# A change to a kernel

A Trainium2 kernel in raw Bass. Each change is traced through the code before it is run; then its result is given, and at the end why.

## The inputs

From the reference program:

~~~python
D_MODEL = 1024
BATCH = 1
SEQ = 512
DEPTH = 1
GRID_W = 64
MEM_LEN = 256
N_BRANCHES = 3
RET_HEADS = 4
RET_QK_DIM = 128
RET_V_DIM = 256
RET_CHUNK = 128
ROPE_BASE = 10000.0
NA_HEADS = 8
NA_HEAD_DIM = 64
NA_ROWS = 8
NA_COLS = 16
XA_HEADS = 4
XA_HEAD_DIM = 128
MOE_GROUPS = 4
MOE_EXPERTS_PER_GROUP = 4
MOE_TOP_K = 2
MOE_D_FF = 512
RMS_EPS = 1e-6
GN_EPS = 1e-5
RET_QK_WIDTH = RET_HEADS * RET_QK_DIM
RET_V_WIDTH = RET_HEADS * RET_V_DIM
NA_WIDTH = NA_HEADS * NA_HEAD_DIM
XA_WIDTH = XA_HEADS * XA_HEAD_DIM
IN_SPLITS = (RET_QK_WIDTH, RET_QK_WIDTH, RET_V_WIDTH, RET_V_WIDTH, NA_WIDTH, NA_WIDTH, NA_WIDTH, XA_WIDTH, N_BRANCHES * D_MODEL)
IN_WIDTH = 2 * RET_QK_WIDTH + 2 * RET_V_WIDTH + 3 * NA_WIDTH + XA_WIDTH + N_BRANCHES * D_MODEL
DEPTH_2 = 2
CTX_LEN = 256
ROPE_THETA = 10000.0
EPS = 1e-6
Q_BLOCK = 128
MLA_HEADS = 4
MLA_Q_RANK = 256
MLA_KV_RANK = 128
MLA_NOPE = 64
MLA_ROPE = 32
MLA_V = 64
DIFF_HEADS = 4
DIFF_QK = 32
DIFF_V = 2 * DIFF_QK
GQA_HEADS = 8
def setup_inputs(seed=0):
    out = dict(first_inputs(seed))
    for name, value in second_inputs(seed + 1).items():
        if name != "x":
            out[name + "_2"] = value
    return out
def setup_inputs(seed=0):
    import zlib
    import numpy as np
    out = dict(_drawn_inputs(seed))
    spreads = {}
    factors = {'ret_norm_gain': 14.223,
     'na_rpb': 12.648,
     'g_mem': 8.0,
     'b_router_group': 26.715,
     'b_router_expert': 22.706,
     'g_final': 2.79,
     'g_attn_pre_2': 3.048,
     'g_mla_q_2': 8.0,
     'g_mla_kv_2': 6.485,
     'lambda_q2_2': 4.429,
     'lambda_k2_2': 7.562,
     'g_diff_sub_2': 24.024,
     'g_gqa_q_2': 8.0,
     'g_gqa_k_2': 8.0,
     'g_ffn_post_2': 2.897,
     'g_ffn': 5.349,
     'g_attn_post_2': 4.95,
     'lambda_q1_2': 8.0,
     'lambda_k1_2': 8.0}
    for name, (base, spread) in spreads.items():
        noise = np.random.default_rng([zlib.crc32(name.encode()), seed]).standard_normal(out[name].shape)
        drawn = base * np.exp(spread * noise) if base else spread * noise
        out[name] = jnp.asarray(drawn.astype(out[name].dtype))
    for name, factor in factors.items():
        out[name] = (out[name] * factor).astype(out[name].dtype)
    return out
~~~

## The kernel

This version passes the check below. Parts that the changes do not touch are left out, as marked.

~~~python
import math
from contextlib import ExitStack, contextmanager
import numpy as np
import concourse.bass as bass
from concourse import mybir
P = 128
D = 1024
KT = D // P
SEQ = 512
# ... lines 10 to 15 stand in the diff
BLOCKS = 16
CHUNK = BLOCKS * P
RING = 3
RET_HEADS, NA_HEADS, XA_HEADS = 4, 8, 4
GRID_W, GRID_H, WIN = 64, 8, 32
# ... lines 21 to 26 stand in the diff
RPB_RUN = 7 * 31 + WIN + 16
DIFFS = SEQ + 3 * P
BIG = 1e30
ARENA = 25184
ADA_TILES = LAYERS * 48
ADA_STEP = ADA_TILES // (3 * KT)
MOE_FIRST = 96
GROUPS, IN_GROUP = 4, EXPERTS // 4
# ... lines 35 to 40 stand in the diff
    items = [("g_mix", 8), ("ret_gain", 8), ("g_mem", 8), ("g_ffn", 8), ("g_final", 8), ("decay", 8),
             ("router_bias", 80), ("c", 16), ("b_ada", 2 * ADA_TILES)]
    for l in range(LAYERS):
        items += [(f"{n}{l}", w) for n, w in (
            ("attn_pre", 8), ("attn_post", 8), ("mla_q", 2), ("mla_kv", 1), ("diff_sub", 1), ("gqa_q", 1),
            ("gqa_k", 1), ("ffn_pre", 8), ("ffn_post", 8), ("lambda", 4))]
# ... lines 47 to 51 left out
    at, out = 0, {}
# ... lines 53 to 58 left out
class Signal:
    def __init__(self, nc, ctx, name, known):
        self.name, self.sem = name, ctx.enter_context(nc.semaphore(name))
        self.n, self.points, self.new, self.known = 0, {}, [], known.get(name)
    def on(self, *key, also=None):
        self.n += 1
        for k in (key, also):
            if k is not None:
                assert k not in self.points, k
                self.points[k] = (self.n, 0, 1)
                self.new.append(k)
        return self.sem, 1
    def at(self, *key, i=None):
        if self.known is None:
            return self.sem, 1
        first, step, trips = self.known[key]
        if i is None:
            return self.sem, first + step * (trips - 1)
        return self.sem, i * step + first
@contextmanager
def repeated(engine, trips, signals):
    start = [s.n for s in signals]
    for s in signals:
        s.new = []
    with engine.Fori(0, trips) as i:
        yield i
    for s, n0 in zip(signals, start):
        step = s.n - n0
        for k in s.new:
            s.points[k] = (s.points[k][0], step, trips)
        s.n = n0 + step * trips
class Chunks:
    def __init__(self):
        self.block = 0
def program(nc, ins, out, known):
    PAR, n_par = param_layout()
    CON, n_con = const_layout()
    stream = ins["stream"]
    n_chunks = stream.shape[0]
    with ExitStack() as ctx:
        def sb(name, *shape):
            return ctx.enter_context(nc.sbuf_tensor(name, [P, *shape], F32))
        def sem(name):
# ... lines 102 to 107 stand in the diff
        par = sb("par", n_par)
        con = sb("con", n_con)
        w_router = sb("w_router", KT, 20)
        mods = sb("mods", ADA_TILES, 2)
        silu_c = sb("silu_c", KT, 2)
        cols = sb("cols", 64)
# ... lines 114 to 120 stand in the diff
            return par[:, a:a + w]
        def cc(name):
            a, w = CON[name]
            return con[:, a:a + w]
        def area(offset, *dims):
            n = int(np.prod(dims))
            assert offset + n <= ARENA, (offset, dims)
            v = arena[:, offset:offset + n]
            if len(dims) == 2:
                v = v.rearrange("p (a b) -> p a b", a=dims[0])
            if len(dims) == 3:
                v = v.rearrange("p (a b c) -> p a b c", a=dims[0], b=dims[1])
            return v
# ... lines 134 to 161 left out
        diff_q, diff_k = area(6144, 2, ALL), area(7680, 2, ALL)
        gqa_q, gqa_k = area(9216, 4, ALL), area(12288, ALL)
        val = area(13056, 6, 640)
        prob = work[:, :, :].rearrange("p a b -> p (a b)")[:, 3072:3072 + 3 * ALL].rearrange("p (a b) -> p a b", a=3)
        prob_t = area(16896, 2, 6, SEQ)
        q_low, kv_low, k_pe = area(16896, 2, ALL), area(18432, ALL), area(19200, ALL)
        w_small = area(19968, 2 * 384 + 512)
        trig = area(23040, 4, SEQ)
# ... lines 170 to 177 stand in the diff
            R[name] = route[:, at:at + 4 * w].rearrange("p (t n) -> p t n", t=4)
            at += 4 * w
        for name, w in (("gm", 4), ("best", 4), ("gw", 4), ("em", 4), ("n", 4), ("units", 4), ("slot", 4), ("from", 8),
                        ("over", 4 * UNITS), ("ug", UNITS), ("w", 4 * UNITS)):
# ... lines 182 to 184 left out
        signals = {}
# ... lines 186 to 189 left out
        loaded = [sem(f"chunk_loaded{r}") for r in range(RING)]
        inputs_loaded = sem("inputs_loaded")
        context_loaded = sem("context_loaded")
        slots_loaded = sem("slots_loaded")
        late_loaded = sem("late_loaded")
        stored = sem("stored")
        streamed, summed, scored = signal("pe", "streamed"), signal("pe", "summed"), signal("pe", "scored")
# ... lines 197 to 202 stand in the diff
        ends = {}
        known_ends = known.get("ends")
        seen = {}
        def stage(name, e, wait=True):
# ... lines 207 to 209 left out
            ends[(name, n)] = [s.n for s in signals[name]]
            if known_ends is None or not wait:
                return
            for other in ("pe", "act", "dve"):
                for s, value in zip(signals[other], known_ends[(other, n)]):
                    if value > before[1].get(s.name, 0):
                        e.wait_ge(s.sem, value)
                        before[1][s.name] = value
        block = ctx.enter_context(nc.Block())
        @block.sync
        def _(sp):
            for dst, src in ((x[:, :, 0:SEQ], ins["xT"]), (x[:, :, SEQ:ALL], ins["memT"]), (par[:], ins["par"]),
                             (con[:], ins["con"]), (trig128, ins["trig128"]), (dist, ins["dist"]),
                             (rpb, ins["rpb"]), (w_router[:], ins["w_router"])):
                sp.dma_start(dst, src).then_inc(inputs_loaded, 16)
            def load(n, source, i=None):
                sp.dma_start(ring[:, n % RING], source).then_inc(loaded[n % RING], 16)
            for n in range(MOE_FIRST):
                if n >= RING:
                    sp.wait_ge(*streamed.at("chunk", n - RING))
# ... lines 230 to 232 left out
            sp.wait_ge(*small.at("unit groups"))
            group = sp.value_load(unit_group[0:1, 0:1], min_val=0, max_val=GROUPS - 1)
            for j in range(UNIT_CHUNKS):
                n = MOE_FIRST + j
                sp.wait_ge(*(streamed.at("chunk", n - RING, i=0) if j >= RING else streamed.at("chunk", n - RING)))
                load(n, unit_chunk(group, j))
            with sp.Fori(1, UNITS) as i:
                group = sp.value_load(unit_group[0:1, bass.ds(i, 1)], min_val=0, max_val=GROUPS - 1)
                for j in range(UNIT_CHUNKS):
                    n = MOE_FIRST + j
                    if j >= RING:
                        sp.wait_ge(*streamed.at("chunk", n - RING, i=i))
                    else:
                        sp.wait_ge(*streamed.at("chunk", n + UNIT_CHUNKS - RING, i=i - 1))
# ... lines 247 to 256 stand in the diff
            sp.wait_ge(stored, 16)
        @block.gpsimd
        def _(pool):
            pool.wait_ge(*normed.at("norm_mem done"))
            nc.gpsimd.dma_start(x[:, :, SEQ:ALL], ins["ctxT"]).then_inc(context_loaded, 16)
            pool.wait_ge(*normed.at("norm_moe", 0, "end"))
            nc.gpsimd.dma_start(slot_row, ins["slot_row"]).then_inc(slots_loaded, 16)
# ... lines 264 to 271 stand in the diff
            return [dict(src=[src(k, c0, cn) for k in range(nk)], ones=mean_of, inv=1.0 / n, write=write,
                         piece=(c0, cn), parts=parts) for c0, cn in pieces]
        def slots(jobs):
            at, user, out_ = 0, {}, []
            for j, job in enumerate(jobs):
                own = []
# ... lines 278 to 284 left out
        def norm_pe(pe, tag, jobs, square_at=None):
            for j, job in enumerate(jobs):
                cn, parts = job["piece"][1], job["parts"]
                if j >= 2:
                    pe.wait_ge(*rooted.at(tag, j - 2))
# ... lines 290 to 296 left out
        def moved_ready(tag, pieces):
            return lambda j, k: moved_at(tag, k * pieces + j)
        def norm_act(act, tag, jobs, ready=None):
            for j in range(len(jobs) + 1):
                if j < len(jobs):
                    job = jobs[j]
                    cn, parts = job["piece"][1], job["parts"]
                    for k, (s, user) in enumerate(slots(jobs)[j]):
                        if user is not None:
                            act.wait_ge(*summed.at(tag, user))
                        if ready and ready(j, k):
                            act.wait_ge(*ready(j, k))
                        nc.scalar.activation(tmp[0:parts, s, 0:cn], job["src"][k], ACT.Square)\
                            .then_inc(*squared.on(tag, j, k))
                if j >= 1:
                    job = jobs[j - 1]
                    cn, parts = job["piece"][1], job["parts"]
                    act.wait_ge(*summed.at(tag, j - 1))
                    if j >= 3:
                        act.wait_ge(*inverted.at(tag, j - 3))
                    nc.scalar.activation(std[0:parts, (j - 1) % 2, 0:cn], ps[0:parts, (j - 1) % 2, 0:cn], ACT.Sqrt,
                                         bias=cols[0:parts, job.get("eps", 0):job.get("eps", 0) + 1],
                                         scale=job["inv"]).then_inc(*rooted.on(tag, j - 1))
# ... lines 320 to 329 left out
        def write_scaled(dst, gain, shift=None, final=None):
            def write(dve, tag, j, piece, r):
# ... lines 332 to 334 left out
                for k in range(nk):
                    key = (tag, j, "end") if k == nk - 1 and not shift else (tag, j, k)
# ... lines 337 to 339 left out
                if shift:
                    for k in range(nk):
                        dve.wait_ge(*normed.at(tag, j, k))
                        nc.vector.tensor_scalar(dst(k, c0, cn), dst(k, c0, cn), shift(k, c0), None, ALU.add)\
                            .then_inc(*normed.on(tag, j, "end" if k == nk - 1 else f"shifted{k}"))
            return write
        def write_residual(gain):
            def write(dve, tag, j, piece, r):
                c0, cn = piece
                job = job_of[tag][j]
                for k in range(KT):
                    nc.vector.scalar_tensor_tensor(out=job["src"][k], in0=job["src"][k], scalar=gain(k, c0), in1=r,
                                                   op0=ALU.mult, op1=ALU.mult).then_inc(*normed.on(tag, j, k))
                for k in range(KT):
                    dve.wait_ge(*normed.at(tag, j, k))
                    nc.vector.tensor_tensor(x[:, k, c0:c0 + cn], x[:, k, c0:c0 + cn], job["src"][k], ALU.add)\
                        .then_inc(*normed.on(tag, j, "end" if k == KT - 1 else f"added{k}"))
            return write
        job_of = {}
        def xs(k, c0, cn):
            return x[:, k, c0:c0 + cn]
        def hs(k, c0, cn):
# ... lines 362 to 372 left out
        def scal(kind, k, c0):
            a = 8 + (kind * 2 + (1 if c0 >= SEQ else 0)) * 8 + k
            return cols[:, a:a + 1]
        def mod(l, which, k, c0):
            return mods[:, l * 48 + which * 8 + k, (1 if c0 >= SEQ else 0):(2 if c0 >= SEQ else 1)]
        for l in range(LAYERS):
            own = BOTH if l < LAYERS - 1 else SEQ_ONLY
            job_of["attn_pre", l] = norm_jobs(xs, KT, BOTH, ones, D, write_scaled(
                hs, lambda k, c0: scal(0, k, c0), lambda k, c0, l=l: mod(l, 0, k, c0)))
# ... lines 382 to 388 stand in the diff
                return q_low[:, k, c0:c0 + cn]
            def kv(k, c0, cn):
                return kv_low[:, c0:c0 + cn]
            jobs = norm_jobs(kv, 1, BOTH, ones, 128, write_scaled(kv, lambda k, c0, l=l: pc(f"mla_kv{l}")))
            jobs += norm_jobs(low, 2, own, ones, 256, write_scaled(low, lambda k, c0, l=l: pc(f"mla_q{l}", k)))
# ... lines 394 to 410 left out
        chunks = Chunks()
        def take(pe, i=None, first=0, count=1):
            b = chunks.block
            n, o = b // BLOCKS, b % BLOCKS
            if o == 0:
                if i is None:
                    pe.wait_ge(loaded[n % RING], 16 * (n // RING + 1))
                else:
                    pe.wait_ge(loaded[n % RING], i * (16 * UNIT_CHUNKS // RING) + 16 * (n // RING + 1))
# ... lines 420 to 423 left out
        def group(pe, key, banks, rhs, K, pieces, out_cols=None, i=None):
            for k in range(K):
                w = take(pe, i)
                for pi, (c0, cn) in enumerate(pieces):
                    mm = pe.matmul(ps[:, banks[pi], 0:cn], w, rhs(k, c0, cn), start=(k == 0), stop=(k == K - 1))
                    last = pi == len(pieces) - 1
                    also = chunk_end() if last else None
                    if k == K - 1:
                        mm.then_inc(*streamed.on(*key, pi, also=also))
                    elif also:
                        mm.then_inc(*streamed.on(*also))
        def after_norm(pe, tag, shifted=False):
            for j in range(max(0, len(job_of[tag]) - 2), len(job_of[tag])):
                pe.wait_ge(*rooted.at(tag, j))
            def ready(k, pi):
                pe.wait_ge(*normed.at(tag, pi, "end" if k == KT - 1 else f"shifted{k}" if shifted else k))
            return ready
        def first_chunk(pe, keys, banks, rhs, pieces, ready):
            w = [[take(pe) for _ in range(KT)] for _ in keys]
            for pi, (c0, cn) in enumerate(pieces):
                for t, key in enumerate(keys):
                    for k in range(KT):
                        if t == 0:
                            ready(k, pi)
                        mm = pe.matmul(ps[:, banks[t][pi], 0:cn], w[t][k], rhs(k, c0, cn), start=(k == 0),
                                       stop=(k == KT - 1))
                    last = pi == len(pieces) - 1 and t == len(keys) - 1
                    mm.then_inc(*streamed.on(*key, pi, also=chunk_end() if last else None))
# ... lines 452 to 459 left out
        def project_pe(pe, tag, ms, K, rhs, pieces_of, ready=None):
            g = 0
            for m in range(ms):
                pieces = pieces_of(m)
# ... lines 464 to 709 left out
        KINDS = [("mla", hd, 96 ** -0.5) for hd in range(MLA_H)] + [("gqa", hd, 64 ** -0.5) for hd in range(GQA_H)] + \
                [("diff", hd, 32 ** -0.5) for hd in range(2 * DIFF_H)]
        def block2_attention(l, on_context):
# ... lines 713 to 715 left out
            def score(u, k0, kn):
                kind, hd, _ = KINDS[u // per_head]
                q, k, _, _ = head_parts(kind, hd)
                a = q0 + (u % per_head) * P
                return q[:, a:a + P], k[:, key0 + k0:key0 + k0 + kn]
            def mix(n):
                _, _, v0, (_, _, half) = head_parts(*KINDS[n][:2])
                o = ps[half * 64:half * 64 + 64, 6 + n % 2, 0:width]
                last = keys // P - 1
# ... lines 725 to 749 left out
        def rope_dve(dve, tag, jobs):
            for j, (a, p0, n, m, c, s) in enumerate(jobs):
# ... lines 752 to 756 left out
                nc.vector.tensor_tensor(t, ps[p0:p0 + n, j % 8, :], s[p0:p0 + n], ALU.mult).then_inc(*roped.on(tag, "sine", j))
                nc.vector.tensor_tensor(a, a, c[p0:p0 + n], ALU.mult).then_inc(*roped.on(tag, "cosine", j))
                dve.wait_ge(*roped.at(tag, "cosine", j))
                nc.vector.tensor_tensor(a, a, t, ALU.add).then_inc(*roped.on(tag, "sum", j))
        def to_tiles(*bufs):
            flat = [b[:, t, :] for b in bufs for t in range(b.shape[1])]
            return lambda m, c0, cn, s: (flat[m][:, c0:c0 + cn], s)
# ... lines 764 to 772 left out
        def in2_pieces(l):
            return lambda m: SEQ_ONLY if m < 8 and l == LAYERS - 1 else BOTH
        plain = {
            "ret_qk": (8, KT, hs, seq_only, to_tiles(ret_q, ret_k)),
            "na_in": (12, KT, hs, seq_only, na_store),
            "xa_k": (4, KT, lambda k, c0, cn: h[:, k, SEQ:ALL], lambda m: [(0, CTX)], to_tiles(xa_k)),
            "xa_q": (4, KT, hs, seq_only, to_tiles(xa_q)),
        }
        for l in range(LAYERS):
# ... lines 782 to 788 stand in the diff
                project_pe(e, tag, ms, K, rhs, pieces_of, ready)
            else:
                project_move(e, which, tag, ms, pieces_of, dst)
# ... lines 792 to 809 left out
        def lifts(l):
            own = BOTH if l < LAYERS - 1 else SEQ_ONLY
# ... lines 812 to 830 left out
        def lift_move(e, which, l):
            jobs = lifts(l)
            for g, (n, cn, _, d) in enumerate(jobs):
# ... lines 834 to 836 left out
                also = ("lift done", l) if g >= len(jobs) - 2 else None
                s = ps[0:n, g % 8, 0:cn]
                if which == 0:
# ... lines 840 to 846 stand in the diff
                stage("pe", pe, wait)
            pe.wait_ge(inputs_loaded, 16 * 8)
            norm_pe(pe, "norm_x", job_of["norm_x"])
            begin(wait=False)
            run_plain(pe, "pe", "ret_qk", after_norm(pe, "norm_x"))
# ... lines 852 to 858 left out
            for hd in range(RET_HEADS):
                for jt in range(4):
                    if hd:
                        pe.wait_ge(*fused.at("decayed", hd - 1, jt))
                    pe.matmul(ps[:, jt, :], ret_k[:, hd, jt * P:(jt + 1) * P], ret_q[:, hd, :], start=True, stop=True)\
                        .then_inc(*scored.on("ret", hd, jt))
                for e in range(2):
                    if hd:
                        pe.wait_ge(*act_moved.at("ret_y", hd - 1, e))
                    for jt in range(4):
                        pe.wait_ge(*fused.at("decayed", hd, jt))
# ... lines 870 to 958 left out
            with repeated(pe, UNITS, signals["pe"]) as i:
# ... lines 960 to 975 left out
                def down(e):
# ... lines 977 to 988 left out
                for e in range(IN_GROUP):
# ... lines 990 to 994 left out
                    if e >= 2:
                        pe.wait_ge(*fused.at("moe", "hid", e - 2, i=i))
                    gate_or_up(e, "up", 2 * (e % 2) + 1)
                    if e == 1:
                        pe.wait_ge(*act_moved.at("moe", "y", i=i - 1))
                        pe.wait_ge(*dve_moved.at("moe", "y", i=i - 1))
# ... lines 1001 to 1019 left out
            for l in range(LAYERS):
                own = BOTH if l < LAYERS - 1 else SEQ_ONLY
# ... lines 1022 to 1028 left out
                if l == LAYERS - 1:
                    for k in range(KT):
                        ready(k, 1)
                run_plain(pe, "pe", ("in2", l), ready)
                begin()
                run_values(pe, "pe", ("diff_v", l))
                begin()
                run_values(pe, "pe", ("gqa_v", l))
# ... lines 1037 to 1043 stand in the diff
                begin()
                for a in attentions[l]:
                    attend_pe(pe, a)
# ... lines 1047 to 1050 left out
                run_plain(pe, "pe", ("out2", l))
                begin()
                norm_pe(pe, ("attn_post", l), job_of["attn_post", l])
# ... lines 1054 to 1071 stand in the diff
            assert chunks.block == (n_chunks + (UNITS - GROUPS) * UNIT_CHUNKS) * BLOCKS
        @block.scalar
        def _(act):
            def begin(wait=True):
                stage("act", act, wait)
            act.wait_ge(inputs_loaded, 16 * 8)
            act.wait_ge(*small.at("epsilons"))
            norm_act(act, "norm_x", job_of["norm_x"])
            begin()
            nc.scalar.activation(silu_c[:].rearrange("p a b -> p (a b)"), pc("c", 0, 16), ACT.Silu).then_inc(*act_moved.on("silu_c"))
            nc.scalar.activation(route[:, 0:8], pc("decay", 0, 8), ACT.Abs).then_inc(*act_moved.on("abs"))
            act.wait_ge(*act_moved.at("abs"))
# ... lines 1084 to 1093 left out
            for hd in range(RET_HEADS):
                act.wait_ge(*fused.at("exponent", hd))
                if hd >= 2:
                    act.wait_ge(*fused.at("decayed", hd - 2, 3))
                nc.scalar.activation(ret_e[:, hd % 2, :], ret_t, ACT.Exp).then_inc(*exped.on("ret", hd))
                for e in range(2):
                    act.wait_ge(*attended.at("ret", hd, e))
                    nc.scalar.activation(ret_y[:, 2 * hd + e, :], ps[:, 4 + e, :], ACT.Copy).then_inc(*act_moved.on("ret_y", hd, e))
# ... lines 1102 to 1105 left out
            for m in range(8):
                act.wait_ge(*streamed.at("ret_gate", m, 0))
                nc.scalar.activation(tmp[:, m, :], ps[:, m, :], ACT.Silu).then_inc(*gated.on("ret_gate", m))
# ... lines 1109 to 1146 left out
            with repeated(act, UNITS, signals["act"]) as i:
                for e in range(IN_GROUP):
# ... lines 1149 to 1152 left out
                    if e >= 1:
                        act.wait_ge(*turned.at("moe", e - 1, i=i))
                        nc.scalar.activation(hid_t[:, (e - 1) % 2].rearrange("p a b -> p (a b)"), ps[:, 4, :], ACT.Copy)\
                            .then_inc(*act_moved.on("moe", "hid_t", e - 1))
                act.wait_ge(*attended.at("gather", "next", 0, i=i))
                nc.scalar.activation(unit_h[:, 0:4, :].rearrange("p a b -> p (a b)"), ps[:, 7, :], ACT.Copy)\
                    .then_inc(*act_moved.on("gather", "next"))
                e = IN_GROUP - 1
                act.wait_ge(*turned.at("moe", e, i=i))
                nc.scalar.activation(hid_t[:, e % 2].rearrange("p a b -> p (a b)"), ps[:, 4, :], ACT.Copy)\
                    .then_inc(*act_moved.on("moe", "hid_t", e))
                act.wait_ge(*streamed.at("moe", "down", 0, i=i))
                nc.scalar.activation(unit_y[:, bass.ds(i * D, 512)], ps[:, 5, :], ACT.Copy).then_inc(*act_moved.on("moe", "y"))
# ... lines 1166 to 1169 left out
            for l in range(LAYERS):
                own = BOTH if l < LAYERS - 1 else SEQ_ONLY
# ... lines 1172 to 1192 left out
                norm_act(act, ("diff", l), job_of["diff", l])
                begin()
                run_plain(act, 0, ("out2", l))
                begin(wait=False)
# ... lines 1197 to 1214 stand in the diff
            def begin(wait=True):
                stage("dve", dve, wait)
            def then(instruction, *key):
                instruction.then_inc(*small.on(*key))
                dve.wait_ge(*small.at(*key))
# ... lines 1220 to 1226 left out
            nc.vector.tensor_scalar(one_e, e_, 1.0, None, ALU.add).then_inc(*small.on("one plus"))
# ... lines 1228 to 1247 left out
            for hd in range(RET_HEADS):
                if hd:
                    dve.wait_ge(*exped.at("ret", hd - 1))
                nc.vector.tensor_scalar(ret_t, dist[:, 1, :], lg[:, 4 + hd:5 + hd], None, ALU.mult)\
                    .then_inc(*fused.on("backward", hd))
                dve.wait_ge(*fused.at("backward", hd))
# ... lines 1254 to 1378 left out
            with repeated(dve, UNITS, signals["dve"]) as i:
# ... lines 1380 to 1387 left out
                nc.vector.tensor_copy(unit_h[:, 4:8, :].rearrange("p a b -> p (a b)"), ps[:, 0, :])\
                    .then_inc(*dve_moved.on("gather", "next"))
                dve.wait_ge(*streamed.at("moe", "down", 1, i=i))
                nc.vector.tensor_copy(unit_y[:, bass.ds(i * D + 512, 512)], ps[:, 6, :]).then_inc(*dve_moved.on("moe", "y"))
            begin()
            for m in range(KT):
                dve.wait_ge(*attended.at("put", m))
                nc.vector.tensor_tensor(x[:, m, 0:SEQ], x[:, m, 0:SEQ], ps[:, m, :], ALU.add)\
                    .then_inc(*dve_moved.on("moe result", m, also=("moe done",) if m == KT - 1 else None))
# ... lines 1397 to 1399 left out
            for l in range(LAYERS):
                own = BOTH if l < LAYERS - 1 else SEQ_ONLY
# ... lines 1402 to 1421 left out
                run_plain(dve, 1, ("in2", l))
# ... lines 1423 to 1425 left out
                run_values(dve, 1, ("gqa_v", l))
                begin()
                norm_dve(dve, ("low", l), job_of["low", l])
# ... lines 1429 to 1434 stand in the diff
                    nc.vector.tensor_copy(mla_k[64:96, hd, :], k_pe[64:96, :]).then_inc(*dve_moved.on("k_pe", l, hd))
                begin()
# ... lines 1437 to 1439 left out
                for t in range(2):
                    w = ALL if l < LAYERS - 1 else SEQ
                    nc.vector.scalar_tensor_tensor(out=out_1[:, t, 0:w], in0=out_2[:, t, 0:w], scalar=cols[:, 7:8],
                                                   in1=out_1[:, t, 0:w], op0=ALU.mult, op1=ALU.add)\
                        .then_inc(*fused.on("difference", l, t))
# ... lines 1445 to 1447 left out
                run_plain(dve, 1, ("out2", l))
                begin()
                norm_dve(dve, ("attn_post", l), job_of["attn_post", l])
                begin()
# ... lines 1452 to 1467 stand in the diff
            normed.points[("final",)] = (normed.n, 0, 1)
    return {**{s.name: s.points for v in signals.values() for s in v}, "ends": ends}
def _blocks(w):
    k, m = w.shape
    return w.reshape(k // P, P, m // P, P).transpose(2, 0, 1, 3).reshape(-1, P, P)
# ... lines 1473 to 1475 left out
def _interleaved(*ws):
    tiles = [_blocks(w).reshape(w.shape[1] // P, w.shape[0] // P, P, P) for w in ws]
    return np.concatenate([t[m] for m in range(tiles[0].shape[0]) for t in tiles])
def _stream(a):
# ... lines 1480 to 1482 left out
    def branch(b, y):
        out = []
        for m in range(KT):
            for j, v in enumerate((gates[b], y)):
                v = _blocks(v[:, m * P:(m + 1) * P])
                half = v.shape[0] // 2
# ... lines 1489 to 1494 left out
    for g in range(GROUPS):
        gate, up, down = (a[f"w_exp_{n}"][0, g] for n in ("gate", "up", "down"))
        for e in range(IN_GROUP):
            out += [_side_by_side(gate[e]), _side_by_side(up[e])]
            if 1 <= e < IN_GROUP - 1:
                out.append(_side_by_side(down[e - 1]))
        out += [_side_by_side(down[IN_GROUP - 2]), _side_by_side(down[IN_GROUP - 1])]
    for l in range(LAYERS):
        v = a["w_in_2"][l]
        k_pe = np.zeros((D, P), v.dtype)
        k_pe[:, 64:96] = v[:, 384:416]
        gq = v[:, 1184:1696].reshape(D, 2, 4, 64).transpose(0, 2, 1, 3).reshape(D, 512)
# ... lines 1507 to 1513 stand in the diff
def _columns(v):
    return v.reshape(-1, P).T
def _params(a):
    lay, n = param_layout()
    out = np.zeros((P, n), np.float32)
    def put(name, v):
        first, w = lay[name]
        out[:v.shape[0], first:first + w] = v
# ... lines 1522 to 1539 left out
def _rotation(half):
    out = np.zeros((P, P), np.float32)
    for m in range(P):
        first = m % (2 * half) < half
        out[m + half if first else m - half, m] = -1.0 if first else 1.0
    return out
def _constants():
# ... lines 1547 to 1549 left out
    def put(name, v):
        first, w = lay[name]
# ... lines 1552 to 1555 left out
    for half in (64, 32, 16):
# ... lines 1557 to 1570 left out
    def trig(ang):
# ... lines 1572 to 1582 left out
def _near_bias(rpb):
    flat = np.pad(rpb.reshape(-1), (16, 32))
    q = np.arange(P)
    first = 16 + (7 - q % 8) * 31 - q // 8 - 1
    at = first[:, None, None] + 465 * np.arange(NA_HEADS)[None, :, None] + np.arange(RPB_RUN)[None, None, :]
# ... lines 1588 to 1590 left out
def kernel(**inputs):
# ... lines 1592 to 1601 left out
    def build(known):
        nc = bacc.Bacc("TRN2", target_bir_lowering=False, num_devices=1)
        ins = {n: nc.dram_tensor(f"in_{n}", v.shape, mybir.dt.from_np(v.dtype), kind="ExternalInput").ap()
# ... lines 1605 to 1607 left out
    _, counted = build({})
# ... lines 1609 to 1613 left out
~~~

## The check

Each version is built for the chip and then run in the instruction-level simulator with its race detector on. The run must end, and the outputs must be finite and agree with the reference within bounds. A version can fail by a data race, a semaphore race, a deadlock, NaN or inf, wrong values, a read of memory that it has not written, or a refusal by the build. The simulator fills memory that was never written with NaN and refuses most reads of bytes that still belong to an earlier tile.

## Change 1, to the kernel above

~~~diff
--- before.py
+++ after.py
@@ -10,6 +10,7 @@
 CTX = 256
 ALL = SEQ + CTX
 F32 = mybir.dt.float32
+F32R = mybir.dt.float32r
 ACT = mybir.ActivationFunctionType
 ALU = mybir.AluOpType
 AX = mybir.AxisListType.X
@@ -21,6 +22,11 @@
 EXPERTS, D_FF = 16, 512
 HIDDEN = 2816
 HT = HIDDEN // P
+PART = 4
+FFN_LOOPS, LAST_PART = HT // PART, HT % PART
+HALF = 8
+SPLITS = 3
+FFN_HALVES = 3 * HT
 LAYERS = 2
 MLA_H, DIFF_H, GQA_H = 4, 4, 8
 LAM_INIT = [0.8 - 0.6 * math.exp(-0.3 * l) for l in range(LAYERS)]
@@ -35,6 +41,7 @@
 EXPERT_CHUNKS = 3 * D * D_FF // (P * CHUNK)
 UNIT_CHUNKS = IN_GROUP * EXPERT_CHUNKS
 UNITS = SEQ // P + GROUPS - 1
+FFN_FIRST = [MOE_FIRST + UNITS * UNIT_CHUNKS + l * (12 + FFN_HALVES // 2) + 12 for l in range(LAYERS)]
 SLOTS = (UNITS + 1) * P
 def param_layout():
     at, out = 0, {}
@@ -102,6 +109,7 @@
             return ctx.enter_context(nc.semaphore(name))
         ring = sb("ring", RING, CHUNK)
         x = sb("x", KT, ALL)
+        h_at = nc.sbuf_base
         h = sb("h", KT, ALL)
         work = sb("work", 12, SEQ)
         tmp, std, rstd = work[:, 0:8], work[:, 8:10], work[:, 10:12]
@@ -114,7 +122,10 @@
         stat = sb("stat", 8, 4)
         route = sb("route", 640)
         unit_group = ctx.enter_context(nc.sbuf_tensor("unit_group", [P, 8], mybir.dt.int32))
+        arena_at = nc.sbuf_base
         arena = sb("arena", ARENA)
+        h_round = nc.alloc_sbuf_tensor_at("h_round", [P, KT, ALL], F32R, offset=h_at)
+        arena_round = nc.alloc_sbuf_tensor_at("arena_round", [P, ARENA], F32R, offset=arena_at)
         ps = ctx.enter_context(nc.psum_tensor("ps", [P, 8, 512], F32))
         def pc(name, j=0, w=1):
             a = PAR[name][0] + j
@@ -170,8 +181,17 @@
         out_1 = tmp[:, 0:3, :].rearrange("p a b -> p (a b)").rearrange("p (a b) -> p a b", a=2)
         out_2 = tmp[:, 3:6, :].rearrange("p a b -> p (a b)").rearrange("p (a b) -> p a b", a=2)
         attn_y = area(0, KT, ALL)
-        ffn_hid = area(0, HT, ALL)
-        ffn_y = area(16896, KT, ALL)
+        def pair(offset, *dims):
+            n = int(np.prod(dims))
+            return (area(offset, *dims),
+                    arena_round[:, offset:offset + n].rearrange("p (a b) -> p a b", a=dims[0]) if len(dims) == 2
+                    else arena_round[:, offset:offset + n])
+        h_rest, h_low = pair(0, KT, ALL)
+        hid_high_read, hid_high = pair(6144, PART, ALL)
+        hid_rest, hid_low = pair(6144 + PART * ALL, PART, ALL)
+        w_high_read, w_high = pair(12288, SPLITS, HALF * P)
+        _, w_low = pair(12288 + SPLITS * HALF * P, SPLITS, HALF * P)
+        ffn_y = area(18432, KT, ALL)
         R, at = {"rank": cc("rank").rearrange("p (t n) -> p t n", t=4)}, 64
         for name, w in (("lg", 20), ("gd", 4), ("eq", 4), ("cand", 4), ("g1", 4), ("ge", 4), ("ig", 4), ("ed", 4),
                         ("ee", 4), ("e2", 4), ("o1", 4), ("o2", 4), ("rk", 4), ("cmp", 4)):
@@ -197,6 +217,8 @@
         turned, attended, multiplied = signal("pe", "turned"), signal("pe", "attended"), signal("pe", "multiplied")
         squared, rooted, exped = signal("act", "squared"), signal("act", "rooted"), signal("act", "exped")
         act_moved, gated = signal("act", "act_moved"), signal("act", "gated")
+        high_split, low_split = sem("high_split"), sem("low_split")
+        cleared = sem("cleared")
         normed, inverted, maxed = signal("dve", "normed"), signal("dve", "inverted"), signal("dve", "maxed")
         dve_moved, fused, scaled = signal("dve", "dve_moved"), signal("dve", "fused"), signal("dve", "scaled")
         small, roped = signal("dve", "small"), signal("dve", "roped")
@@ -247,10 +269,14 @@
                     load(n, unit_chunk(group, j))
             after = MOE_FIRST + UNITS * UNIT_CHUNKS
             for n in range(after, n_chunks + (UNITS - GROUPS) * UNIT_CHUNKS):
-                if n - RING < after:
-                    sp.wait_ge(*streamed.at("chunk", n - RING - (UNITS - 1) * UNIT_CHUNKS))
+                last = n - RING
+                layer = [l for l in range(LAYERS) if FFN_FIRST[l] <= last < FFN_FIRST[l] + FFN_HALVES // 2]
+                if layer:
+                    sp.wait_ge(low_split, FFN_HALVES * layer[0] + 2 * (last - FFN_FIRST[layer[0]]) + 2)
+                elif last < after:
+                    sp.wait_ge(*streamed.at("chunk", last - (UNITS - 1) * UNIT_CHUNKS))
                 else:
-                    sp.wait_ge(*streamed.at("chunk", n - RING))
+                    sp.wait_ge(*streamed.at("chunk", last))
                 load(n, stream[n - (UNITS - GROUPS) * UNIT_CHUNKS])
             sp.wait_ge(*normed.at("final"))
             sp.dma_start(out, x[:, :, 0:SEQ]).then_inc(stored, 16)
@@ -264,8 +290,23 @@
             pool.wait_ge(*dve_moved.at("moe done"))
             nc.gpsimd.dma_start(trig, ins["trig"]).then_inc(late_loaded, 16)
             nc.gpsimd.dma_start(w_small, ins["w_small"][0]).then_inc(late_loaded, 16)
-            pool.wait_ge(*normed.at(("ffn_post", 0), 1, "end"))
-            nc.gpsimd.dma_start(w_small, ins["w_small"][1]).then_inc(late_loaded, 16)
+            def low_parts(l, i, count):
+                for q in range(count):
+                    c = FFN_FIRST[l] + q // 2
+                    pool.wait_ge(high_split, (i * 12 if i is not None else 12 * FFN_LOOPS) + (FFN_HALVES * l + q + 1))
+                    a = (q % 2) * HALF * P
+                    nc.gpsimd.tensor_tensor(w_low[:, q % SPLITS, :], ring[:, c % RING, a:a + HALF * P],
+                                            w_high_read[:, q % SPLITS, :], ALU.subtract).then_inc(low_split, 1)
+            for l in range(LAYERS):
+                pool.wait_ge(*streamed.at(("out2", l), 0, 0))
+                nc.gpsimd.memset(ffn_y, 0.0).then_inc(cleared, 1)
+                with pool.Fori(0, FFN_LOOPS) as i:
+                    low_parts(l, i, 3 * PART)
+                low_parts(l, None, 3 * LAST_PART)
+                if l < LAYERS - 1:
+                    pool.wait_ge(*normed.at(("ffn_post", l), 1, "end"))
+                    nc.gpsimd.dma_start(w_small, ins["w_small"][l + 1]).then_inc(late_loaded, 16)
+                    nc.gpsimd.dma_start(trig, ins["trig"]).then_inc(late_loaded, 16)
         SEQ_ONLY = [(0, SEQ)]
         BOTH = [(0, SEQ), (SEQ, CTX)]
         def norm_jobs(src, nk, pieces, mean_of, n, write, parts=P):
@@ -382,7 +423,7 @@
             job_of["attn_post", l] = norm_jobs(lambda k, c0, cn: attn_y[:, k, c0:c0 + cn], KT, own, ones, D,
                                                write_residual(lambda k, c0: scal(1, k, c0)))
             job_of["ffn_pre", l] = norm_jobs(xs, KT, own, ones, D, write_scaled(
-                hs, lambda k, c0: scal(0, k, c0), lambda k, c0, l=l: mod(l, 3, k, c0)))
+                lambda k, c0, cn: h_rest[:, k, c0:c0 + cn], lambda k, c0: scal(0, k, c0), lambda k, c0, l=l: mod(l, 3, k, c0)))
             job_of["ffn_post", l] = norm_jobs(lambda k, c0, cn: ffn_y[:, k, c0:c0 + cn], KT, own, ones, D,
                                               write_residual(lambda k, c0: scal(1, k, c0)))
             def low(k, c0, cn):
@@ -782,7 +823,6 @@
             own = (lambda m: BOTH) if l < LAYERS - 1 else seq_only
             plain["in2", l] = (13, KT, hs, in2_pieces(l), in2_store)
             plain["out2", l] = (KT, KT, hs, own, to_tiles(attn_y))
-            plain["down", l] = (KT, HT, lambda k, c0, cn: ffn_hid[:, k, c0:c0 + cn], own, to_tiles(ffn_y))
         def run_plain(e, which, tag, ready=None):
             ms, K, rhs, pieces_of, dst = plain[tag]
             if which == "pe":
@@ -840,7 +880,105 @@
                     nc.scalar.activation(d, s, ACT.Copy).then_inc(*act_moved.on(("lift", l), g, also=also))
                 else:
                     nc.vector.tensor_copy(d, s).then_inc(*dve_moved.on(("lift", l), g, also=also))
-        FFN_LOOP = HT // RING
+        def half_end(l, part, q, i):
+            if q >= 0:
+                return streamed.at("half", l, part, q, i=i) if part == "loop" else streamed.at("half", l, part, q)
+            return streamed.at("half", l, "loop", 3 * PART - 1, i=i - 1) if part == "loop" else \
+                streamed.at("half", l, "loop", 3 * PART - 1)
+        def when(signal_, i, *key):
+            return signal_.at(*key, i=i) if i is not None else signal_.at(*key)
+        def split_products(pe, banks, q, b, high, low, pieces, start, stop):
+            wh, wl = (w[:, q % SPLITS, b * P:(b + 1) * P] for w in (w_high, w_low))
+            for pi, (c0, cn) in enumerate(pieces):
+                pe.matmul(ps[:, banks[pi], 0:cn], wh, high[:, c0:c0 + cn], start=start, stop=False)
+                pe.matmul(ps[:, banks[pi], 0:cn], wh, low[:, c0:c0 + cn], start=False, stop=False)
+            return [pe.matmul(ps[:, banks[pi], 0:cn], wl, high[:, c0:c0 + cn], start=False, stop=stop)
+                    for pi, (c0, cn) in enumerate(pieces)]
+        def ffn_part_pe(pe, l, part, n, i, own):
+            base = FFN_HALVES * l + (0 if part == "loop" else 12 * FFN_LOOPS)
+            def wait_split(q):
+                value = base + q + 1
+                pe.wait_ge(low_split, i * 12 + value if i is not None else value)
+            def wait_down(m, at_part, at_i):
+                for pi in range(len(own)):
+                    pe.wait_ge(*when(dve_moved, at_i, "ffn", l, at_part, m, pi))
+            for t in range(n):
+                for b, what in enumerate(("gate", "up")):
+                    q = 2 * t + b
+                    wait_split(q)
+                    if t >= 2:
+                        for pi in range(len(own)):
+                            pe.wait_ge(*when(fused if b else gated, i, "ffn", l, part, t - 2, pi))
+                    else:
+                        wait_down(4 + 2 * t + b, "loop", i - 1 if i is not None else None)
+                    for k in range(KT):
+                        ends_ = split_products(pe, [4 * (t % 2) + 2 * b + pi for pi in range(len(own))], q, k,
+                                               h_round[:, k, :], h_low[:, k, :], own, k == 0, k == KT - 1)
+                    for pi, mm in enumerate(ends_):
+                        last = pi == len(ends_) - 1
+                        mm.then_inc(*streamed.on("ffn", l, part, what, t, pi, also=("half", l, part, q) if last else None))
+            for m in range(KT):
+                if m >= 4:
+                    wait_down(m - 4, part, i)
+                for k in range(n):
+                    block_ = m * n + k
+                    q = 2 * n + block_ // HALF
+                    if block_ % HALF == 0:
+                        wait_split(q)
+                    if m == 0:
+                        for pi in range(len(own)):
+                            pe.wait_ge(*when(fused, i, "ffn", l, part, "low", k, pi))
+                    ends_ = split_products(pe, [2 * (m % 4) + pi for pi in range(len(own))], q, block_ % HALF,
+                                           hid_high[:, k, :], hid_low[:, k, :], own, k == 0, k == n - 1)
+                for pi, mm in enumerate(ends_):
+                    last = pi == len(ends_) - 1 and block_ % HALF == HALF - 1
+                    mm.then_inc(*streamed.on("ffn", l, part, "down", m, pi, also=("half", l, part, q) if last else None))
+        def high_part(act, l, q, i, free):
+            c = FFN_FIRST[l] + q // 2
+            value = 16 * (c // RING + 1)
+            act.wait_ge(loaded[c % RING], i * (16 * 3 * PART // 2 // RING) + value if i is not None else value)
+            if free is not None:
+                act.wait_ge(*free)
+            a = (q % 2) * HALF * P
+            nc.scalar.activation(w_high[:, q % SPLITS, :], ring[:, c % RING, a:a + HALF * P], ACT.Copy)\
+                .then_inc(high_split, 1)
+        def ffn_part_act(act, l, part, n, i, own):
+            first = 0 if part == "loop" else 12 * FFN_LOOPS
+            for q in range(3 * n):
+                if part == "loop" or q + 2 < 3 * n:
+                    high_part(act, l, first + q + 2, i, half_end(l, part, q - 1, i))
+                t = q // 2
+                if t < n:
+                    for pi, (c0, cn) in enumerate(own):
+                        if q % 2 == 0:
+                            act.wait_ge(*when(streamed, i, "ffn", l, part, "gate", t, pi))
+                            if t >= 2:
+                                act.wait_ge(*when(fused, i, "ffn", l, part, t - 2, pi))
+                            nc.scalar.activation(tmp[:, 2 * (t % 2) + pi, 0:cn], ps[:, 4 * (t % 2) + pi, 0:cn], ACT.Silu)\
+                                .then_inc(*gated.on("ffn", l, part, t, pi))
+                        else:
+                            act.wait_ge(*when(fused, i, "ffn", l, part, t, pi))
+                            nc.scalar.activation(hid_high[:, t, c0:c0 + cn], hid_rest[:, t, c0:c0 + cn], ACT.Copy)\
+                                .then_inc(*act_moved.on("ffn", l, part, "high", t, pi))
+        def ffn_part_dve(dve, l, part, n, i, own):
+            for t in range(n):
+                for pi, (c0, cn) in enumerate(own):
+                    dve.wait_ge(*when(gated, i, "ffn", l, part, t, pi))
+                    dve.wait_ge(*when(streamed, i, "ffn", l, part, "up", t, pi))
+                    nc.vector.tensor_tensor(hid_rest[:, t, c0:c0 + cn], tmp[:, 2 * (t % 2) + pi, 0:cn],
+                                            ps[:, 4 * (t % 2) + 2 + pi, 0:cn], ALU.mult)\
+                        .then_inc(*fused.on("ffn", l, part, t, pi))
+                for pi, (c0, cn) in enumerate(own):
+                    dve.wait_ge(*when(act_moved, i, "ffn", l, part, "high", t, pi))
+                    nc.vector.tensor_tensor(hid_low[:, t, c0:c0 + cn], hid_rest[:, t, c0:c0 + cn],
+                                            hid_high_read[:, t, c0:c0 + cn], ALU.subtract)\
+                        .then_inc(*fused.on("ffn", l, part, "low", t, pi))
+            for m in range(KT):
+                for pi, (c0, cn) in enumerate(own):
+                    dve.wait_ge(*when(streamed, i, "ffn", l, part, "down", m, pi))
+                    nc.vector.tensor_tensor(ffn_y[:, m, c0:c0 + cn], ffn_y[:, m, c0:c0 + cn],
+                                            ps[:, 2 * (m % 4) + pi, 0:cn], ALU.add)\
+                        .then_inc(*dve_moved.on("ffn", l, part, m, pi))
         @block.tensor
         def _(pe):
             def begin(wait=True):
@@ -1037,7 +1175,7 @@
                 begin()
                 norm_pe(pe, ("low", l), job_of["low", l])
                 begin()
-                pe.wait_ge(late_loaded, 16 * (2 + l))
+                pe.wait_ge(late_loaded, 16 * (2 + 2 * l))
                 lift_pe(pe, l)
                 begin()
                 rope_pe(pe, ("rope2", l), rope2)
@@ -1054,18 +1192,15 @@
                 begin()
                 norm_pe(pe, ("ffn_pre", l), job_of["ffn_pre", l])
                 begin(wait=False)
-                n = len(own)
-                first_chunk(pe, [("ffn", l, what, 0) for what in ("gate", "up")],
-                            [[2 * b + pi for pi in range(n)] for b in range(2)], hs, own,
-                            after_norm(pe, ("ffn_pre", l), shifted=True))
-                for m in range(1, HT):
-                    for b, what in enumerate(("gate", "up")):
-                        if m >= 2:
-                            for pi in range(n):
-                                pe.wait_ge(*(gated if b == 0 else fused).at("ffn", l, m - 2, pi))
-                        group(pe, ("ffn", l, what, m), [4 * (m % 2) + 2 * b + pi for pi in range(n)], hs, KT, own)
-                begin()
-                run_plain(pe, "pe", ("down", l))
+                for j in range(len(own)):
+                    pe.wait_ge(*rooted.at(("ffn_pre", l), j))
+                    for k in range(KT):
+                        pe.wait_ge(*fused.at("h_low", l, j, k))
+                assert chunks.block == FFN_FIRST[l] * BLOCKS
+                with repeated(pe, FFN_LOOPS, signals["pe"]) as i:
+                    ffn_part_pe(pe, l, "loop", PART, i, own)
+                ffn_part_pe(pe, l, "last", LAST_PART, None, own)
+                chunks.block += FFN_HALVES * HALF
                 begin()
                 norm_pe(pe, ("ffn_post", l), job_of["ffn_post", l])
                 begin()
@@ -1197,18 +1332,19 @@
                 norm_act(act, ("attn_post", l), job_of["attn_post", l], moved_ready(("out2", l), len(own)))
                 begin(wait=False)
                 norm_act(act, ("ffn_pre", l), job_of["ffn_pre", l], x_ready(("attn_post", l)))
-                begin()
-                for m in range(HT):
-                    for pi, (c0, cn) in enumerate(own):
-                        act.wait_ge(*streamed.at("ffn", l, "gate", m, pi))
-                        if m >= 2:
-                            act.wait_ge(*fused.at("ffn", l, m - 2, pi))
-                        nc.scalar.activation(tmp[:, 2 * (m % 2) + pi, 0:cn], ps[:, 4 * (m % 2) + pi, 0:cn], ACT.Silu)\
-                            .then_inc(*gated.on("ffn", l, m, pi))
-                begin()
-                run_plain(act, 0, ("down", l))
+                for j, (c0, cn) in enumerate(own):
+                    for k in range(KT):
+                        act.wait_ge(*normed.at(("ffn_pre", l), j, "end" if k == KT - 1 else f"shifted{k}"))
+                        nc.scalar.activation(h_round[:, k, c0:c0 + cn], h_rest[:, k, c0:c0 + cn], ACT.Copy)\
+                            .then_inc(*act_moved.on("h_high", l, j, k))
+                begin()
+                high_part(act, l, 0, None, None)
+                high_part(act, l, 1, None, None)
+                with repeated(act, FFN_LOOPS, signals["act"]) as i:
+                    ffn_part_act(act, l, "loop", PART, i, own)
+                ffn_part_act(act, l, "last", LAST_PART, None, own)
                 begin(wait=False)
-                norm_act(act, ("ffn_post", l), job_of["ffn_post", l], moved_ready(("down", l), len(own)))
+                norm_act(act, ("ffn_post", l), job_of["ffn_post", l], lambda j, k: dve_moved.at("ffn", l, "last", k, j))
                 begin(wait=False)
         @block.vector
         def _(dve):
@@ -1429,6 +1565,7 @@
                 begin()
                 lift_move(dve, 1, l)
                 begin()
+                dve.wait_ge(late_loaded, 16 * (2 + 2 * l))
                 rope_dve(dve, ("rope2", l), rope2)
                 dve.wait_ge(*roped.at(("rope2", l), "sum", 9))
                 for hd in range(MLA_H):
@@ -1452,16 +1589,16 @@
                 gains(0, f"ffn_pre{l}", 4, 1.0, "ffn_pre", l)
                 gains(1, f"ffn_post{l}", 5, 0.0, "ffn_post", l)
                 norm_dve(dve, ("ffn_pre", l), job_of["ffn_pre", l])
-                begin()
-                for m in range(HT):
-                    for pi, (c0, cn) in enumerate(own):
-                        dve.wait_ge(*gated.at("ffn", l, m, pi))
-                        dve.wait_ge(*streamed.at("ffn", l, "up", m, pi))
-                        nc.vector.tensor_tensor(ffn_hid[:, m, c0:c0 + cn], tmp[:, 2 * (m % 2) + pi, 0:cn],
-                                                ps[:, 4 * (m % 2) + 2 + pi, 0:cn], ALU.mult)\
-                            .then_inc(*fused.on("ffn", l, m, pi))
-                begin()
-                run_plain(dve, 1, ("down", l))
+                for j, (c0, cn) in enumerate(own):
+                    for k in range(KT):
+                        dve.wait_ge(*act_moved.at("h_high", l, j, k))
+                        nc.vector.tensor_tensor(h_low[:, k, c0:c0 + cn], h_rest[:, k, c0:c0 + cn], h[:, k, c0:c0 + cn],
+                                                ALU.subtract).then_inc(*fused.on("h_low", l, j, k))
+                begin()
+                dve.wait_ge(cleared, l + 1)
+                with repeated(dve, FFN_LOOPS, signals["dve"]) as i:
+                    ffn_part_dve(dve, l, "loop", PART, i, own)
+                ffn_part_dve(dve, l, "last", LAST_PART, None, own)
                 begin()
                 norm_dve(dve, ("ffn_post", l), job_of["ffn_post", l])
                 begin()
@@ -1507,7 +1644,11 @@
         out += [_blocks(np.concatenate([v[:, 0:256], v[:, 416:672], gq, v[:, 256:384], k_pe, v[:, 672:928],
                                         v[:, 1696:1824]], axis=1)),
                 _side_by_side(v[:, 928:1184]), _side_by_side(v[:, 1824:1952]), _blocks(a["w_out_2"][l]),
-                _interleaved(a["w_ffn_gate_2"][l], a["w_ffn_up_2"][l]), _blocks(a["w_ffn_down_2"][l])]
+                ]
+        for t in range(0, HT, PART):
+            part = slice(t * P, min(t + PART, HT) * P)
+            out += [_interleaved(a["w_ffn_gate_2"][l][:, part], a["w_ffn_up_2"][l][:, part]),
+                    _blocks(a["w_ffn_down_2"][l][part])]
     out = np.concatenate(out)
     n = out.shape[0] // BLOCKS
     return np.ascontiguousarray(out.reshape(n, BLOCKS, P, P).transpose(0, 2, 1, 3).reshape(n, P, CHUNK))
~~~

### Trace

1. Hunks in order.
 - Constants: F32R, PART=4, FFN_LOOPS=22//4=5, LAST_PART=2, HALF=8, SPLITS=3, FFN_HALVES=66, FFN_FIRST.
 - `h_at`, `arena_at` saved from `nc.sbuf_base`; `h_round`, `arena_round` alias h and arena as F32R.
 - Arena map: h_rest/h_low, hid_high, hid_rest/hid_low, w_high, w_low, ffn_y moved to 18432.
 - New semaphores high_split, low_split, cleared.
 - SP: ring reuse in FFN chunks waits on low_split.
 - Pool: memset of ffn_y, `low_parts`, reloads of w_small and trig.
 - ffn_pre writes h_rest; "down" leaves `plain`.
 - `ffn_part_pe/act/dve`, `high_part`, `split_products`.
 - PE/ACT/DVE sequences swapped; late_loaded waits become 16*(2+2l); the host stream is split by parts.

2. Arena map in words: h_rest 0–6144, hid_high 6144–9216, hid_rest 9216–12288, w_high 12288–15360, w_low 15360–18432, ffn_y 18432–24576, below ARENA 25184. h_low shares h_rest's bytes and hid_low shares hid_rest's, so both subtractions work in place at equal addresses. SBUF does not grow. `arena_at` equals the arena's start only if the allocator adds no padding; `x` and `ring` are 24576 bytes each, so h is safe, while n_con is not printed. No printed line shows padding; a residual risk.

3. Stream order. `_interleaved` of a 4-tile part gives 4*2*8=64 blocks, 8 halves, half q=2t+b with block k. `_blocks` of the 512x1024 down slice is m-major with 4 k blocks: 32 blocks, 4 halves, `block_ = m * n + k`. That is 12 halves a part. The last part has 32 blocks (4 halves) plus 16 (2 halves). Sum 5*12+6=66 halves, 33 chunks. Before it: in2 104 blocks, values 16+8, out2 64, together 192=12 chunks. FFN_FIRST agrees.

4. Ring counts. Each trip uses 6 chunks, 2 per ring slot, and `16 * 3 * PART // 2 // RING` = 32 = two increments. At trip 0, ACT's q=10 calls high_part(12), chunk FFN_FIRST+6: same slot as chunk 0, value 32 more. The last part's chunks start at +30, a multiple of 3, so pool's `c % RING` with c=FFN_FIRST+q//2 hits the right slot. SP waits `FFN_HALVES * layer[0] + 2 * (last - FFN_FIRST[layer[0]]) + 2`: chunk 0 frees at 2, chunk 32 of layer 0 at 66. Pool increments after its subtraction, which follows ACT's copy, so both ring readers are covered. Each slot's loads are a dependent chain.

5. Is a w_high slot overwritten early? high_part(q+2) uses slot (q-1)%3 and waits `half_end(l, part, q - 1, i)`. The PE's half q-1 waited on low_split, so the pool read of w_high also ended. For q=0, trip 0, the target is first-step, already passed; trip 3 waits trip 2's half 11; the last part waits the final trip. 12 and 60 are multiples of 3. Pool's w_low write to that slot comes after high_split q, hence after PE half q-3. Halves 0 and 1 at entry follow ACT's `begin()`; their old tenants gqa_k and val were read by the PE before out2.

6. PSUM banks. Gate t uses 4*(t%2)+pi, up adds 2; down m uses 2*(m%4)+pi. Entry: t=0 gate waits down 4 (banks 0,1), up down 5, t=1 gate 6, up 7, each of the previous trip. For t=2 gate waits gated 0, up waits fused 0.
 Suspicion: at m=0,k=0 the PE waits only fused "low" 0, while banks 0,1 hold gate t=2. The same step has `wait_split(8)`. Half 8 is made at ACT's q=6, after its q=4 silu of t=2 and its q=5 wait on fused t=2. The order therefore runs ACT, pool, PE. m=1 (banks 2,3) is covered by that fused wait. m=2,3 use banks 4–7; m=0,k=3 has waited on "low" 3. In the last part, half 4 follows ACT's q=0 and q=1, which cover t=0; k=1 covers t=1. The bank question closes there. For m≥4, `wait_down(m - 4, part, i)` guards reuse.

7. Accumulation. Only the first `wh*high` product at k==0 has start=True; each piece has its own bank, so no other group's start clears it. Per the Trainium skill, the first matmul of a group clears the bank's written bits and the rest add; 512 fp32 fill exactly one bank.

8. DVE read-after-write through ffn_y: trip i+1 adds into ffn_y[m] written in trip i with no own-engine wait printed. The Trainium skill says the pipeline drain does not make this safe by itself. But PE's next trip waits dve_moved for m=4..7, and DVE then waits gated and streamed values that follow it, which closes the order. hid_rest to hid_low: DVE waits act_moved "high", which ACT produces after `fused.at("ffn", l, part, t, pi)`. The h_low subtraction likewise waits on act_moved "h_high", after normed.

9. tmp, hid_high and hid_rest reuse in the next trip: silu t=0 waits streamed gate 0, issued after the PE's down phase, which consumed all "low" values. hid writes wait on streamed up/fused after all down matmuls; the skill states matmuls complete in program order. Within a part, silu t≥2 waits fused t-2.

10. Deadlock trial. ACT q=0: high 2, then silu 0 after gate half 0, whose high part came before the loop. q=1: high 3 needs half 0. q=7: high 9 needs half 6, then copy t=3 needs fused 3; PE half 8 needs high 8 from q=6, and "low" 3 from q=7. q=9: high 11 needs half 8, already feedable. q=11: high 13 needs half 10. Pool needs only high_split; chunk 4 waits chunk 1's halves 2,3. In the last part the highs stop at half 65. No cycle.

11. Pool memset 18432–24576 follows out2's first product. It covers kv_low, k_pe, w_small, part of prob_t and trig. PE's earlier matmuls are complete; rope and k_pe moves feed attention before out2. DVE waits `cleared, l + 1` before adding. trig is now overwritten, and is reloaded after ffn_post's end; late_loaded is 32 then 64, matching 16*(2+2l) at both PE and DVE. Zeroed context columns in layer 1 are harmless.

12. Removed begins: one per engine (between up and down), so stage numbers match. Their waits are replaced by the per-bank waits of step 6. ffn_post squares wait `dve_moved.at("ffn", l, "last", k, j)`, and PE's `begin()` precedes bank 0/1 reuse. The first FFN matmuls wait rooted for each job and every fused "h_low".

13. Operands. All F32R matmul inputs are written through F32R views: h_round and hid_high by ACT, w_high by ACT, w_low by pool, h_low and hid_low by DVE. GpSimd touches SBUF only. High*high+high*low+low*high drops only low*low, so values should hold. Layer 1's own=SEQ_ONLY reads only written columns.

14. Weighing. No fault follows from a printed line. The riskiest access is the down write into banks 0,1 at m=0,k=0, closed by `wait_split(q)` for half 8. Remaining doubt: the saved arena base and builder treatment of F32R aliases. The forecast is a pass.

Verdict before the run: it passes the check (chance of passing: 75 in 100).

### Result

The version read memory that it had not written, or went out of bounds.

~~~text
RuntimeError: Attempt to read data for sbuf tensor h (id: 8) accessed memory that's potentially conflicting with
  - h_round_49 (line 127, 
~~~

## Trying a fix

The printed message, cut inside its first entry, refuses a read through `h` (id 8) of bytes held by `h_round_49`, the alias made at line 127. ACT copies `h_rest` into `h_round[:, k, c0:c0 + cn]`. After its "h_high" wait, DVE subtracts `h[:, k, c0:c0 + cn]`: the same bytes, still owned by the other tensor. The order is right; the name that reads is wrong. That `h` operand set the fault off. The read has to go through the tensor that last wrote the bytes, while the F32R aliases stay for the matmuls. The same slip stands twice more: `w_high_read` and `hid_high_read` are views of `arena` over bytes that ACT writes through `arena_round`. All three reads are moved to the rounded views.

~~~diff
--- before.py
+++ after.py
@@ -188,7 +188,7 @@
                     else arena_round[:, offset:offset + n])
         h_rest, h_low = pair(0, KT, ALL)
-        hid_high_read, hid_high = pair(6144, PART, ALL)
+        _, hid_high = pair(6144, PART, ALL)
         hid_rest, hid_low = pair(6144 + PART * ALL, PART, ALL)
-        w_high_read, w_high = pair(12288, SPLITS, HALF * P)
+        _, w_high = pair(12288, SPLITS, HALF * P)
         _, w_low = pair(12288 + SPLITS * HALF * P, SPLITS, HALF * P)
         ffn_y = area(18432, KT, ALL)
@@ -297,5 +297,5 @@
                     a = (q % 2) * HALF * P
                     nc.gpsimd.tensor_tensor(w_low[:, q % SPLITS, :], ring[:, c % RING, a:a + HALF * P],
-                                            w_high_read[:, q % SPLITS, :], ALU.subtract).then_inc(low_split, 1)
+                                            w_high[:, q % SPLITS, :], ALU.subtract).then_inc(low_split, 1)
             for l in range(LAYERS):
                 pool.wait_ge(*streamed.at(("out2", l), 0, 0))
@@ -972,5 +972,5 @@
                     dve.wait_ge(*when(act_moved, i, "ffn", l, part, "high", t, pi))
                     nc.vector.tensor_tensor(hid_low[:, t, c0:c0 + cn], hid_rest[:, t, c0:c0 + cn],
-                                            hid_high_read[:, t, c0:c0 + cn], ALU.subtract)\
+                                            hid_high[:, t, c0:c0 + cn], ALU.subtract)\
                         .then_inc(*fused.on("ffn", l, part, "low", t, pi))
             for m in range(KT):
@@ -1593,5 +1593,5 @@
                     for k in range(KT):
                         dve.wait_ge(*act_moved.at("h_high", l, j, k))
-                        nc.vector.tensor_tensor(h_low[:, k, c0:c0 + cn], h_rest[:, k, c0:c0 + cn], h[:, k, c0:c0 + cn],
+                        nc.vector.tensor_tensor(h_low[:, k, c0:c0 + cn], h_rest[:, k, c0:c0 + cn], h_round[:, k, c0:c0 + cn],
                                                 ALU.subtract).then_inc(*fused.on("h_low", l, j, k))
                 begin()
~~~

Each rounded value is now read through the tensor that wrote it; `h_rest` and `hid_rest` are still written and read through `arena`. Addresses, counts and waits do not change. The new risk is a subtraction with one F32 and one F32R input, which the build could refuse on DVE or Pool. Layer 1 could also read arena bytes left by `arena_round` in lines not printed. Neither looks likely, so a pass is the better bet. Chance of passing: 72 in 100.

The patched version passed the check.

The pass confirms that the mismatch of names was the fault and that the build takes F32 and F32R inputs in one subtraction; the patched version was not run on a chip. The patch only quiets the check: addresses, order and waits are as before, and no overlap or part of the change is given up. The `w_high` and `hid_high` hunks were not tested alone, so the run does not prove that each was needed. No other printed place needs mending.

## Why change 1 failed

The rule that decides the case comes from the stated check, which refuses most reads of bytes that still belong to an earlier tile, those of these subtractions among them: in such a read the tensor name has to be the one under which the bytes were last written. The overlap alone is not enough. The patched version keeps both allocations and still reads `h` through `hs`, and those reads follow writes under the name `h`.

Addresses and waits do not change, so the patch meets a rule about names. By the code a chip reads the same bytes in the same order behind the same semaphore; only the checker objects (not run). In the earlier kernel no printed line lays a second name over `h`.

The trace in hindsight. Step 13 is true but stopped short. It checked that every matmul input is written through an F32R view, but not under which name the subtractions read those bytes. Step 8 closed the reads with "likewise waits on act_moved "h_high", after normed": an order, not a name. Step 2 examined the aliases only for their addresses. Step 14's "No fault follows from a printed line" is false: it left "builder treatment of F32R aliases" as a vague doubt, although the refusal is stated with the check. Setting the name of ACT's output beside the name of DVE's operand would have shown the mismatch.

The recounted arena words, 33 chunks, ring values and bank order stand, and the patched version passed with them unchanged.

To carry over. When a change lays a second tensor over an existing one to get another dtype, list for each read the name under which those bytes were last written; a correct semaphore order does not satisfy a checker that tracks bytes by tensor.
